# A change to a kernel

A Trainium2 kernel in Tile. Each change is traced through the code before it is run; then its result is given, and at the end why.

## The reference

~~~python
import jax, jax.numpy as jnp
from jax import lax
import numpy as np
D_MODEL = 1024
BATCH = 1
SEQ = 1024
DEPTH = 1
GRID_W = 64
Q_BLOCK = 128
ROPE_THETA = 10000.0
EPS = 1e-6
H_A = 8
QK_NOPE = 64
QK_ROPE = 32
V_DIM_A = 64
Q_LORA = 256
KV_LORA = 128
H_B = 8
KV_B = 2
HD_B = 64
D_FF = 4 * D_MODEL
PLE_DIM = 256
IN_SPLITS = [Q_LORA, KV_LORA + QK_ROPE, H_B * HD_B, KV_B * HD_B, KV_B * HD_B, D_MODEL, D_MODEL]
D_IN = sum(IN_SPLITS)
kernel_name = "hybrid_mla_axial_gqa_gated_block"
def rmsnorm(x, g):
    xf = x.astype(jnp.float32)
    y = xf * lax.rsqrt(jnp.mean(xf * xf, axis=-1, keepdims=True) + EPS)
    return (y * g.astype(jnp.float32)).astype(x.dtype)
def rope_angles(pos, dim):
    inv = ROPE_THETA ** (-jnp.arange(0, dim, 2, dtype=jnp.float32) / dim)
    return pos.astype(jnp.float32)[:, None] * inv[None, :]
def apply_rope(x, ang):
    cos = jnp.cos(ang)[None, :, None, :].astype(x.dtype)
    sin = jnp.sin(ang)[None, :, None, :].astype(x.dtype)
    x1, x2 = jnp.split(x, 2, axis=-1)
    return jnp.concatenate([x1 * cos - x2 * sin, x1 * sin + x2 * cos], axis=-1)
def blocked_attention(q, k, v):
    B, S, Hk, G, dk = q.shape
    nb = S // Q_BLOCK
    qb = q.reshape(B, nb, Q_BLOCK, Hk, G, dk).transpose(1, 0, 2, 3, 4, 5)
    def one_block(qblk):
        s = jnp.einsum("bqhgd,bkhd->bhgqk", qblk, k).astype(jnp.float32)
        pr = jax.nn.softmax(s, axis=-1).astype(v.dtype)
        return jnp.einsum("bhgqk,bkhd->bqhgd", pr, v)
    o = lax.map(one_block, qb)
    return o.transpose(1, 0, 2, 3, 4, 5).reshape(B, S, Hk * G, v.shape[-1])
def setup_inputs(seed: int = 0) -> dict:
    key = jax.random.key(seed)
    ks = jax.random.split(key, 24)
    f32 = jnp.float32
    def w(k, shape, fan_in):
        return jax.random.normal(k, shape, f32) * (fan_in ** -0.5)
    def gain(k, shape):
        return 1.0 + 0.05 * jax.random.normal(k, shape, f32)
    L = DEPTH
    return {
        "x": jax.random.normal(ks[0], (BATCH, SEQ, D_MODEL), f32),
        "p": jax.random.normal(ks[1], (DEPTH, BATCH, SEQ, PLE_DIM), f32),
        "g_mix": gain(ks[2], (L, D_MODEL)),
        "w_in": w(ks[3], (L, D_MODEL, D_IN), D_MODEL),
        "g_qa": gain(ks[4], (L, Q_LORA)),
        "w_qb": w(ks[5], (L, Q_LORA, H_A * (QK_NOPE + QK_ROPE)), Q_LORA),
        "g_kva": gain(ks[6], (L, KV_LORA)),
        "w_kvb": w(ks[7], (L, KV_LORA, H_A * (QK_NOPE + V_DIM_A)), KV_LORA),
        "g_qn": gain(ks[8], (L, HD_B)),
        "g_kn": gain(ks[9], (L, HD_B)),
        "w_oa": w(ks[10], (L, H_A * V_DIM_A, D_MODEL), H_A * V_DIM_A),
        "w_ob": w(ks[11], (L, H_B * HD_B, D_MODEL), H_B * HD_B),
        "w_o": w(ks[12], (L, D_MODEL, D_MODEL), D_MODEL),
        "g_mlp": gain(ks[13], (L, D_MODEL)),
        "w_up": w(ks[14], (L, D_MODEL, D_FF), D_MODEL),
        "w_down": w(ks[15], (L, D_FF, D_MODEL), D_FF),
        "g_ple": gain(ks[16], (L, D_MODEL)),
        "w_ple_gate": w(ks[17], (L, D_MODEL, D_MODEL), D_MODEL),
        "w_ple": w(ks[18], (L, PLE_DIM, D_MODEL), PLE_DIM),
        "g_final": gain(ks[19], (D_MODEL,)),
    }
def reference(x, p, g_mix, w_in, g_qa, w_qb, g_kva, w_kvb, g_qn, g_kn, w_oa, w_ob, w_o,
              g_mlp, w_up, w_down, g_ple, w_ple_gate, w_ple, g_final):
    B, S, D = x.shape
    ROWS = S // GRID_W
    t = jnp.arange(S)
    row = jnp.broadcast_to(jnp.arange(ROWS)[:, None], (ROWS, GRID_W)).reshape(-1)
    col = jnp.broadcast_to(jnp.arange(GRID_W)[None, :], (ROWS, GRID_W)).reshape(-1)
    ang_1d = rope_angles(t, QK_ROPE)
    ang_row = rope_angles(row, HD_B // 2)
    ang_col = rope_angles(col, HD_B // 2)
    split_idx = list(np.cumsum(IN_SPLITS)[:-1])
    scale_a = (QK_NOPE + QK_ROPE) ** -0.5
    scale_b = HD_B ** -0.5
    for i in range(DEPTH):
        h = rmsnorm(x, g_mix[i])
        z = jnp.einsum("bsd,de->bse", h, w_in[i])
        q_lat, kv_lat, qb, kb, vb, gate_a, gate_b = jnp.split(z, split_idx, axis=-1)
        cq = rmsnorm(q_lat, g_qa[i])
        qa = jnp.einsum("bsr,re->bse", cq, w_qb[i]).reshape(B, S, H_A, QK_NOPE + QK_ROPE)
        qa_nope, qa_rope = jnp.split(qa, [QK_NOPE], axis=-1)
        qa_rope = apply_rope(qa_rope, ang_1d)
        c_kv, k_pe = jnp.split(kv_lat, [KV_LORA], axis=-1)
        c_kv = rmsnorm(c_kv, g_kva[i])
        k_pe = apply_rope(k_pe[:, :, None, :], ang_1d)
        kva = jnp.einsum("bsr,re->bse", c_kv, w_kvb[i]).reshape(B, S, H_A, QK_NOPE + V_DIM_A)
        ka_nope, va = jnp.split(kva, [QK_NOPE], axis=-1)
        qa_full = (jnp.concatenate([qa_nope, qa_rope], axis=-1) * scale_a)[:, :, :, None, :]
        ka_full = jnp.concatenate([ka_nope, jnp.broadcast_to(k_pe, (B, S, H_A, QK_ROPE))], axis=-1)
        oa = blocked_attention(qa_full, ka_full, va).reshape(B, S, H_A * V_DIM_A)
        ya = jnp.einsum("bse,ed->bsd", oa, w_oa[i])
        qb = rmsnorm(qb.reshape(B, S, H_B, HD_B), g_qn[i])
        kb = rmsnorm(kb.reshape(B, S, KV_B, HD_B), g_kn[i])
        vb = vb.reshape(B, S, KV_B, HD_B)
        qr, qc = jnp.split(qb, 2, axis=-1)
        qb = jnp.concatenate([apply_rope(qr, ang_row), apply_rope(qc, ang_col)], axis=-1)
        kr, kc = jnp.split(kb, 2, axis=-1)
        kb = jnp.concatenate([apply_rope(kr, ang_row), apply_rope(kc, ang_col)], axis=-1)
        qb = (qb * scale_b).reshape(B, S, KV_B, H_B // KV_B, HD_B)
        ob = blocked_attention(qb, kb, vb).reshape(B, S, H_B * HD_B)
        yb = jnp.einsum("bse,ed->bsd", ob, w_ob[i])
        merged = jax.nn.sigmoid(gate_a) * ya + jax.nn.sigmoid(gate_b) * yb
        x = x + jnp.einsum("bsd,de->bse", merged, w_o[i])
        h2 = rmsnorm(x, g_mlp[i])
        u = jax.nn.relu(jnp.einsum("bsd,df->bsf", h2, w_up[i]))
        x = x + jnp.einsum("bsf,fd->bsd", u * u, w_down[i])
        h3 = rmsnorm(x, g_ple[i])
        gate = jax.nn.sigmoid(jnp.einsum("bsd,de->bse", h3, w_ple_gate[i]))
        x = x + gate * jnp.einsum("bsk,kd->bsd", p[i], w_ple[i])
    return rmsnorm(x, g_final)
_drawn_inputs = setup_inputs
def setup_inputs(seed=0):
    import zlib
    import numpy as np
    out = dict(_drawn_inputs(seed))
    spreads = {}
    factors = {'g_mix': 8.0,
     'g_qa': 8.0,
     'g_kva': 8.0,
     'g_qn': 8.0,
     'g_kn': 8.0,
     'g_ple': 200.0,
     'g_mlp': 5.852,
     'p': 3.418,
     'w_ple_gate': 4.874,
     'w_ple': 3.408}
    for name, (base, spread) in spreads.items():
        noise = np.random.default_rng([zlib.crc32(name.encode()), seed]).standard_normal(out[name].shape)
        drawn = base * np.exp(spread * noise) if base else spread * noise
        out[name] = __import__('jax').numpy.asarray(drawn.astype(out[name].dtype))
    for name, factor in factors.items():
        out[name] = (out[name] * factor).astype(out[name].dtype)
    return out
~~~

## The kernel

This version passes the check below. Parts that the changes do not touch are left out, as marked.

~~~python
from contextlib import ExitStack
import numpy as np
import concourse.bass as bass
from concourse import mybir
from concourse.masks import make_identity
from concourse._compat import with_exitstack
# ... lines 7 to 12 stand in the diff
PSUM = bass.MemoryType.PSUM
P = 128
S = 1024
D = 1024
NS = S // P
# ... lines 18 to 31 stand in the diff
QL, KVL = 256, 128
HB, KVB, HDB = 8, 2, 64
DFF = 4096
PLE = 256
C_KV = QL
# ... lines 37 to 44 stand in the diff
                        cos_a, sin_a, cos_b, sin_b, out):
    nc = tc.nc
    pe, act, dve, pool = nc.tensor, nc.scalar, nc.vector, nc.gpsimd
    x, p, out = x[0], p[0, 0], out[0]
    w_in, w_qb, w_kvb, w_oa, w_ob, w_o = w_in[0], w_qb[0], w_kvb[0], w_oa[0], w_ob[0], w_o[0]
    w_up, w_down, w_ple_gate, w_ple = w_up[0], w_down[0], w_ple_gate[0], w_ple[0]
    cpool = ctx.enter_context(tc.tile_pool(name="cpool", bufs=1))
# ... lines 52 to 59 stand in the diff
        return bpool.tile(shape, dt, tag="big", name=name)
    def bank(name):
        return psB.tile([P, 512], F32, tag="b1", name=name)
    def bank2(name):
        t = psA.tile([P, 2, 512], F32, tag="b2", name=name)
        return t.rearrange("p a b -> p (a b)")
    def raw_tile(name, shape):
        return wpool.tile(shape, F32, tag="raw", name=f"raw_{name}")
    def load_split(name, src, shape, pool_=None, tag="w", eng=dve):
        q = wpool if pool_ is None else pool_
        raw = raw_tile(name, shape)
        for dst, s in src(raw):
            nc.sync.dma_start(dst, s)
        hi = q.tile(shape, F32R, tag=tag + "H", name=f"hi_{name}")
        act.copy(hi, raw)
        lo = q.tile(shape, F32R, tag=tag + "L", name=f"lo_{name}")
        eng.tensor_tensor(lo, raw, hi.bitcast(F32), ALU.subtract)
        return hi, lo
    def w_tile(name, w, r0, nr, c0, ncol, **kw):
        def src(raw):
            return [(raw, w[r0:r0 + nr * P, c0:c0 + ncol].rearrange("(k p) c -> p k c", p=P))]
        return load_split(name, src, [P, nr, ncol], **kw)
    def mm3(ps, pairs):
        n = len(pairs)
        for i, (ah, al, bh, bl) in enumerate(pairs):
            pe.matmul(ps, ah, bh, start=(i == 0), stop=False)
            pe.matmul(ps, ah, bl, start=False, stop=False)
            pe.matmul(ps, al, bh, start=False, stop=(i == n - 1))
    ident = cpool.tile([P, P], F32, name="ident")
# ... lines 89 to 101 stand in the diff
    gkva_b = zp.tile([P, KVL], F32, name="gkva_b", bufs=1)
    gqn_b = zp.tile([P, HDB], F32, name="gqn_b", bufs=1)
    gkn_b = zp.tile([P, HDB], F32, name="gkn_b", bufs=1)
    cosb = zp.tile([P, NS, HDB], F32, name="cosb", bufs=1)
    sinb = zp.tile([P, NS, HDB], F32, name="sinb", bufs=1)
    def gain(q, name, src):
        t = q.tile([P, D], F32, tag="gain", name=name, bufs=1)
        nc.sync.dma_start(t, src.broadcast_to([P, D]))
        return t
    def rstd(name, ssq, n, dim):
        v = tp.tile([P, 8], F32, tag="var", name=f"v_{name}", bufs=4)
        dve.tensor_scalar(v[:, :n], ssq, 1.0 / dim, EPS, op0=ALU.mult, op1=ALU.add)
# ... lines 114 to 118 left out
        act.activation(scratch, src, AF.Square, accum_out=ssq)
        return rstd(name, ssq, 1, dim)
    def norm_rows(name, src, xn, scratch, g, spread=False):
# ... lines 122 to 127 left out
    def norm_cols(name, xn, dh, dl, c0, pair=True):
# ... lines 129 to 137 left out
    def rope_b(name, rows, g, s, nh):
# ... lines 139 to 144 left out
        r = rstd(name, ssq[:, :nh], nh, HDB)
        dve.tensor_tensor(r3, r3, r[:, :nh].unsqueeze(2).broadcast_to([P, nh, HDB]), ALU.mult)
        dve.tensor_tensor(r3, r3, g.unsqueeze(1).broadcast_to([P, nh, HDB]), ALU.mult)
        t1 = zp.tile([P, 512], F32, tag="rc", name=f"t1_{name}", bufs=1)
        dve.tensor_tensor(t1[:, :w].rearrange("p (h c) -> p h c", h=nh), r3,
                          cosb[:, s].unsqueeze(1).broadcast_to([P, nh, HDB]), ALU.mult)
        t2 = zp.tile([P, 512], F32, tag="rb", name=f"t2_{name}", bufs=1)
        q5 = rows.rearrange("p (h a t c) -> p h a t c", h=nh, a=2, t=2)
        t5 = t2[:, :w].rearrange("p (h a t c) -> p h a t c", h=nh, a=2, t=2)
        sb = sinb[:, s].rearrange("p (a t c) -> p a t c", a=2, t=2)
        for a in range(2):
            dve.tensor_tensor(t5[:, :, a], q5[:, :, a, ::-1, :],
# ... lines 157 to 170 stand in the diff
    hH = [big(f"hH{h}", [P, NK, 512]) for h in range(2)]
    hL = [big(f"hL{h}", [P, NK, 512]) for h in range(2)]
    za = big("za", [P, NS, NA], F32)
    def row_mm(name, s, ws, ncol):
        ps = bank(f"z_{name}_{s}")
        h, sl = s // 4, slice((s % 4) * P, (s % 4 + 1) * P)
        mm3(ps[:, :ncol], [(hH[h][:, k, sl], hL[h][:, k, sl]) + ws(k) for k in range(NK)])
        return ps
    def quad(name, w, c0, **kw):
        t = [w_tile(f"{name}_{j}", w, 4 * P * j, 4, c0, 256, **kw) for j in range(2)]
        return lambda k: (t[k // 4][0][:, k % 4], t[k // 4][1][:, k % 4])
    def chunk_a(s):
        act.copy(za[:, s], row_mm("a", s, lambda k: (aH[:, k], aL[:, k]), NA)[:, :NA])
    gmix_b = None
    for s in range(NS):
        xt = zp.tile([P, D], F32, tag="xs", name=f"x{s}", bufs=3)
        nc.sync.dma_start(xt, x[s * P:(s + 1) * P, :])
        if s == 0:
            gmix_b = gain(zp, "gmix_b", g_mix)
        junk = zp.tile([P, D], BF16, tag="junk", name=f"junk{s}", bufs=1)
        norm_rows(f"mix{s}", xt, xt, junk, gmix_b)
        norm_cols(f"mix{s}", xt, hH[s // 4], hL[s // 4], (s % 4) * P, pair=s > 0)
        for u in range(2 * s, 2 * s + 2) if s < 2 else ():
            ks = slice(2 * u, 2 * u + 2)
            raw = zp.tile([P, 2, NA], F32, tag=("zH", "zL")[u % 2], name=f"raw_a{u}")
            nc.sync.dma_start(raw, w_in[2 * u * P:(2 * u + 2) * P, 0:NA].rearrange("(k p) c -> p k c", p=P))
            act.copy(aH[:, ks], raw)
            (dve if u < 2 else pool).tensor_tensor(aL[:, ks], raw, aH[:, ks].bitcast(F32), ALU.subtract)
        if s > 0:
            chunk_a(s - 1)
    for t, src in ((gqa_b, g_qa), (gkva_b, g_kva), (gqn_b, g_qn), (gkn_b, g_kn)):
        nc.sync.dma_start(t, src.broadcast_to(list(t.shape)))
# ... lines 203 to 214 stand in the diff
        rope_a(f"kpe{s}", kpe_rows[:, s:s + 1], za[:, s, C_KV + KVL:NA].unsqueeze(1), s, 1)
        for nm, c0, w, g in (("cq", 0, QL, gqa_b), ("ck", C_KV, KVL, gkva_b)):
            v = za[:, s, c0:c0 + w]
            junk = zp.tile([P, D], BF16, tag="junk", name=f"junk{nm}{s}", bufs=1)
            r = row_rstd(f"{nm}{s}", v, junk[:, :w], w)
            dve.scalar_tensor_tensor(v, v, r[:, 0:1], g, op0=ALU.mult, op1=ALU.mult)
    def lat_cols(s):
        pt = bank(f"ct{s}")
        for k in range(3):
            pe.transpose(pt[:, k * P:(k + 1) * P], za[:, s, k * P:(k + 1) * P], ident)
        v = pt[:, :256].rearrange("p (k s) -> p k s", k=2)
        sl = slice(s * P, (s + 1) * P)
        act.copy(cq[:, 0:2, sl], v)
        act.copy(ckvH[:, sl], pt[:, 256:384])
        sub(cq[:, 2:4, sl], v, cq[:, 0:2, sl])
        sub(ckvL[:, sl], pt[:, 256:384], ckvH[:, sl])
    for s in range(NS):
        ps = row_mm("k", s, wk, 256)
# ... lines 233 to 239 stand in the diff
        wq = quad(f"qb{j}", w_in, C_QB + 256 * j, **kw)
        for s in range(NS):
            act.copy(qb_rows[:, s, 256 * j:256 * (j + 1)], row_mm(f"qb{j}", s, wq, 256)[:, :256])
            if j == 0:
                lat_cols(s)
            else:
                rope_b(f"kb{s}", kb_rows[:, s], gkn_b, s, KVB)
    Kb = big("Kb", [P, 4, S])
    def prep_kb(h):
        pt = bank(f"kbt{h}")
        for i in range(4):
            pe.transpose(pt[:, i * P:(i + 1) * P], kb_rows[:, 4 * h + i], ident)
        sl = slice(512 * h, 512 * (h + 1))
        for v in range(KVB):
            a, b = slice(64 * v, 64 * v + 64), slice(64 - 64 * v, 128 - 64 * v)
            act.copy(Kb[a, 2 * v, sl], pt[a])
# ... lines 256 to 283 stand in the diff
            for i in range(4):
                pe.transpose(pt[:, i * P:(i + 1) * P], qb_rows[:, 4 * h + i, 128 * j:128 * (j + 1)], ident)
            yield
            sl = slice(512 * h, 512 * (h + 1))
            for v in range(2):
                a, b = slice(64 * v, 64 * v + 64), slice(64 - 64 * v, 128 - 64 * v)
# ... lines 290 to 321 stand in the diff
                KT = big("KT", [P, 4, S])
            pt = bank(f"kpt{h}")
            for i in range(4):
# ... lines 325 to 331 stand in the diff
                sub(KT[NOPE:QKA, 2 * j + 1, sl], pt[:ROPE], kp)
        def prep_qT(hd, h):
            w = 2 * (hd % 2)
            sl = slice(512 * h, 512 * (h + 1))
            pt = bank(f"qat{hd}_{h}")
            for i in range(4):
                pe.transpose(pt[:QKA, i * P:(i + 1) * P], qa_rows[hd // 4][:, 4 * h + i, hd % 4], ident)
            yield
            act.mul(QT[:QKA, w, sl], pt[:QKA], SCALE_A)
            dve.scalar_tensor_tensor(QT[:QKA, w + 1, sl], pt[:QKA], SCALE_A, QT[:QKA, w, sl].bitcast(F32),
# ... lines 342 to 351 stand in the diff
        def scores(hd, ps, sl):
            for n in range(2):
                ks = slice(512 * n, 512 * (n + 1))
                if hd < HB:
                    q = QT[:, 2 * ((hd // 2) % 2) + hd % 2, sl]
                    kv = hd // (HB // KVB)
                    pe.matmul(ps[:, ks], q, Kb[:, 2 * kv, ks], start=True, stop=False)
                    pe.matmul(ps[:, ks], q, Kb[:, 2 * kv + 1, ks], start=False, stop=True)
                else:
                    w = 2 * (hd % 2)
                    mm3(ps[:, ks], [(QT[:QKA, w, sl], QT[:QKA, w + 1, sl], KT[:QKA, w, ks], KT[:QKA, w + 1, ks])])
        def values(hd, kt):
# ... lines 364 to 380 stand in the diff
            pt = bank(f"rst{e}_{h}")
            pe.transpose(pt[:8, :P], rs, ident)
            rt = ap.tile([8, P], F32, tag="rt", name=f"rt{e}_{h}", bufs=1)
# ... lines 384 to 543 stand in the diff
        gmlp_b = gain(op, "gmlp_b", g_mlp)
        for h in range(2):
            for n in range(4):
                cs = slice(256 * n, 256 * (n + 1))
                ws = quad(f"wo{h}_{n}", w_o, 256 * n, **({"pool_": op, "tag": "z"} if n % 2 else {}))
                for s in range(4):
                    xr = op.tile([P, 256], F32, tag="xr", name=f"xr{h}_{n}_{s}", bufs=4)
                    r0 = (4 * h + s) * P
                    nc.sync.dma_start(xr, x[r0:r0 + P, cs])
                    ps = bank(f"wo{h}_{n}_{s}")
                    sl = slice(s * P, (s + 1) * P)
# ... lines 555 to 562 left out
    qp = ctx.enter_context(tc.tile_pool(name="qp", bufs=1, reuse_waits="tile"))
    epw = ctx.enter_context(tc.tile_pool(name="epw", bufs=2, reuse_waits="tile"))
# ... lines 565 to 567 left out
    with tc.tile_pool(name="fp", bufs=2, reuse_waits="tile") as fp:
        for b in range(NB):
            u2 = big(f"u2_{b}", [P, 2, 2, S])
            wu = [w_tile(f"up{2 * b + j}", w_up, 0, NK, (2 * b + j) * P, P) for j in range(2)]
            for h, j in ((0, 0), (0, 1), (1, 0), (1, 1)) if b == 0 else ((0, 0), (1, 0), (0, 1), (1, 1)):
                f = 2 * b + j
                wh, wl = wu[j]
# ... lines 575 to 601 left out
            for s in range(NS):
                ps = bank2(f"dn{b}_{s}")
                sl = slice(s * P, (s + 1) * P)
                for n in range(2):
                    cs = slice(512 * n, 512 * (n + 1))
                    mm3(ps[:, cs], [(u2[:, 0, j, sl], u2[:, 1, j, sl], ws[j][0][:, 0, cs], ws[j][1][:, 0, cs])
                                    for j in range(2)])
                xs = X[s // 4][:, s % 4]
# ... lines 610 to 618 left out
    ep = ctx.enter_context(tc.tile_pool(name="ep", bufs=2, reuse_waits="tile"))
    fss = epw.tile([P, NS, 4], F32, name="fss", bufs=1)
    gfin_b = gain(ep, "gfin_b", g_final.unsqueeze(0))
    for h in range(2):
        for n in range(4):
            cs = slice(256 * n, 256 * (n + 1))
            wp = w_tile(f"wp{h}_{n}", w_ple, 0, 2, 256 * n, 256, pool_=epw, tag="p", eng=pool)
            ws = quad(f"pg{h}_{n}", w_ple_gate, 256 * n, eng=pool, **({"pool_": ep, "tag": "z"} if n % 2 else {}))
            for s in range(4):
                sl = slice(s * P, (s + 1) * P)
                st = slice((4 * h + s) * P, (4 * h + s + 1) * P)
                pp = bank(f"pp{h}_{n}_{s}")
# ... lines 631 to 639 left out
                if n == 3:
                    xs = X[h][:, s]
# ... lines 642 to 649 left out
_INS = ['x', 'p', 'g_mix', 'w_in', 'g_qa', 'w_qb', 'g_kva', 'w_kvb', 'g_qn', 'g_kn', 'w_oa', 'w_ob', 'w_o',
# ... lines 651 to 669 left out
def kernel(**inputs):
# ... lines 671 to 675 left out
    src = {n: np.ascontiguousarray(inputs[n]) for n in _INS}
    src.update(_tables())
    for name, a in src.items():
        arrays[f"in_{name}_dram"] = a
        args.append(nc.dram_tensor(f"in_{name}_dram", a.shape, mybir.dt.from_np(a.dtype), kind="ExternalInput").ap())
    for i, (shape, dtype) in enumerate(_OUTS):
        dt = mybir.dt.from_np(np.dtype(dtype))
        args.append(nc.dram_tensor(f"out_{i}_dram", shape, dt, kind="ExternalOutput").ap())
# ... lines 684 to 687 left out
~~~

## The check

Each version is built for the chip and then run in the instruction-level simulator with its race detector on. The run must end, and the outputs must be finite and agree with the reference within bounds. A version can fail by a data race, a semaphore race, a deadlock, NaN or inf, wrong values, a read of memory that it has not written, or a refusal by the build. The simulator fills memory that was never written with NaN and refuses most reads of bytes that still belong to an earlier tile. Tile gives a tile its slot at its first write; tiles of one tag take their slots in the order in which the code first writes them, while other ready work may be reordered; a deadlock over slots is found when the kernel is built.

## Change 1, to the kernel above

~~~diff
--- before.py
+++ after.py
@@ -7,6 +7,8 @@
 F32 = mybir.dt.float32
 F32R = mybir.dt.float32r
 BF16 = mybir.dt.bfloat16
+F16 = mybir.dt.float16
+U32 = mybir.dt.uint32
 AF = mybir.ActivationFunctionType
 ALU = mybir.AluOpType
 AX = mybir.AxisListType
@@ -18,14 +20,31 @@
 NK = D // P
 GRID_W = 64
 THETA = 10000.0
-EP = 6
-O7 = 1
 SPR = 0
 LATE = 2
-PB = 2
-OT = 4
-NOLAG, TRA, SOFF = 0, 1, 0
-SP = [0, 1, 2, 4]
+EB = 3
+HB_ = 4
+NPT = 3
+REV = 1
+STF = 1
+SA = 2
+AVB = 0
+OA = 2
+SPL = [19, 20, 21, 22, 23, 24, 25, 26, 27, 27, 28, 28, 29, 30]
+MA = 1
+Q0 = 4
+SPLIT = 1
+HX = 640
+LX = 768
+GL = 2
+G0 = 1
+QB = 4
+TD = [3]
+HE = [1, 0, 1, 0]
+LE = [1, 1, 0, 1]
+OT = 2
+SOFF = 3
+SP = [0, 4]
 EPS = 1e-6
 HA, NOPE, ROPE, DVA = 8, 64, 32, 64
 QKA = NOPE + ROPE
@@ -37,8 +56,8 @@
 C_QB = QL + KVL + ROPE
 C_KB = C_QB + HB * HDB
 C_GATE = C_KB + 2 * KVB * HDB
-SCALE_A = float(QKA) ** -0.5
-SCALE_B = float(HDB) ** -0.5
+SCALE_A = -float(QKA) ** -0.5
+SCALE_B = -float(HDB) ** -0.5
 @with_exitstack
 def hybrid_block_kernel(ctx: ExitStack, tc, x, p, g_mix, w_in, g_qa, w_qb, g_kva, w_kvb, g_qn, g_kn,
                         w_oa, w_ob, w_o, g_mlp, w_up, w_down, g_ple, w_ple_gate, w_ple, g_final,
@@ -52,8 +71,12 @@
     wpool = ctx.enter_context(tc.tile_pool(name="wpool", bufs=2))
     bpool = ctx.enter_context(tc.tile_pool(name="bpool", bufs=8))
     tp = ctx.enter_context(tc.tile_pool(name="tp", bufs=2))
-    psA = ctx.enter_context(tc.tile_pool(name="psA", bufs=2, space=PSUM))
-    psB = ctx.enter_context(tc.tile_pool(name="psB", bufs=4, space=PSUM))
+    pstack = ctx.enter_context(ExitStack())
+    def psum_pools(name, na, nb):
+        pstack.close()
+        return [pstack.enter_context(tc.tile_pool(name=f"ps{x}{name}", bufs=n, space=PSUM, reuse_waits="tile"))
+                for x, n in (("A", na), ("B", nb))]
+    psA, psB = psum_pools("z", 2, 4)
     def sub(o, a, b):
         dve.tensor_tensor(o, a, b.bitcast(F32), ALU.subtract)
     def big(name, shape, dt=F32R):
@@ -89,13 +112,20 @@
     make_identity(nc, ident)
     mhalf = cpool.tile([P, 8], F32, name="mhalf")
     pool.memset(mhalf, -0.5)
+    phalf = cpool.tile([P, 1], F32, name="phalf")
+    pool.memset(phalf, 0.5)
     cosa = cpool.tile([P, NS, 2, 16], F32, name="cosa")
     sina = cpool.tile([P, NS, 2, 16], F32, name="sina")
+    kpe_rows = cpool.tile([P, NS, ROPE], F32, name="kpe_rows")
     sums = cpool.tile([P, HA + HB, NS], F32, name="sums")
-    kpe_rows = cpool.tile([P, NS, ROPE], F32, name="kpe_rows")
+    gmax = cpool.tile([P, 2], F32, name="gmax")
+    back = cpool.tile([P, 6], F32, name="back")
     gates_d = tc.dram_tile([16, P, S], F32, name="gates_d")
     rs_d = tc.dram_tile([8, 2, 2, 512], F32, name="rs_d")
-    o_d = tc.dram_tile([8, 2, 2, 2, 64, 512], F32, name="o_d")
+    o_d = tc.dram_tile([4, 2, P, 512], F32, name="o_d")
+    vstack = ctx.enter_context(ExitStack())
+    vp = vstack.enter_context(tc.tile_pool(name="vp", bufs=1, reuse_waits="tile"))
+    Vb = vp.tile([P, NS, KVB, HDB * 2], F16, name="Vb")
     zstack = ctx.enter_context(ExitStack())
     zp = zstack.enter_context(tc.tile_pool(name="zp", bufs=2, reuse_waits="tile"))
     gqa_b = zp.tile([P, QL], F32, name="gqa_b", bufs=1)
@@ -157,14 +187,31 @@
                               sb[:, a].unsqueeze(1).broadcast_to([P, nh, 2, 16]), ALU.mult)
         pool.tensor_tensor(rows, t1[:, :w], t2[:, :w], ALU.add)
     def rope_a(name, dst, src, s, nh):
-        t1 = tp.tile([P, 4, 32], F32, tag="rd", name=f"a1_{name}")
-        t2 = tp.tile([P, 4, 32], F32, tag="re", name=f"a2_{name}")
+        t1 = tp.tile([P, 4, 32], F32, tag="rd", name=f"a1_{name}", bufs=1)
+        t2 = tp.tile([P, 4, 32], F32, tag="re", name=f"a2_{name}", bufs=1)
         s4 = src.rearrange("p h (t c) -> p h t c", t=2)
         cb = cosa[:, s].unsqueeze(1).broadcast_to([P, nh, 2, 16])
         sb = sina[:, s].unsqueeze(1).broadcast_to([P, nh, 2, 16])
         dve.tensor_tensor(t1[:, :nh].rearrange("p h (t c) -> p h t c", t=2), s4, cb, ALU.mult)
         dve.tensor_tensor(t2[:, :nh].rearrange("p h (t c) -> p h t c", t=2), s4[:, :, ::-1, :], sb, ALU.mult)
         pool.tensor_tensor(dst, t1[:, :nh], t2[:, :nh], ALU.add)
+    def value_scale(name, cols, unit, n, dst):
+        m = len(cols)
+        ps = bank2(f"vs_{name}")
+        for k, c in enumerate(cols):
+            pe.transpose(ps[:, k * P:(k + 1) * P], c, ident)
+        q = tp.tile([P, 4], F32, tag="vq", name=f"vq_{name}")
+        act.activation(ps[:, :m * P], ps[:, :m * P], AF.Square, accum_out=q[:, 0:1])
+        dve.tensor_tensor(q[:, 0:1], q[:, 0:1], gmax[:, unit:unit + 1], ALU.mult)
+        dve.tensor_scalar(q[:, 0:1], q[:, 0:1], float(n), 1e-30, op0=ALU.mult, op1=ALU.max)
+        pool.tensor_tensor(q[:, 1:2], q[:, 0:1], phalf, ALU.pow)
+        dve.tensor_scalar(q[:, 2:3].bitcast(U32), q[:, 1:2].bitcast(U32), 0x7f800000, None, op0=ALU.bitwise_and)
+        dve.tensor_scalar(dst, q[:, 2:3], 2.0 ** -14, None, op0=ALU.mult)
+        dve.tensor_scalar(q[:, 3:4], q[:, 2:3], 2.0 ** -14, None, op0=ALU.mult)
+        dve.reciprocal(q[:, 0:1], q[:, 3:4])
+        row = bank(f"vr_{name}")[:, :P]
+        pe.transpose(row, q[:, 0:1].broadcast_to([P, P]), ident)
+        return row
     NA = QL + KVL + ROPE
     aH = big("aH", [P, NK, NA])
     aL = big("aL", [P, NK, NA])
@@ -203,12 +250,32 @@
     for t, src in ((cosa, cos_a), (sina, sin_a), (cosb, cos_b), (sinb, sin_b)):
         nc.sync.dma_start(t, src)
     dve.tensor_scalar(gqn_b, gqn_b, SCALE_B, None, op0=ALU.mult)
-    wk = quad("k", w_in, C_KB, eng=pool)
+    for i, g in enumerate((gmix_b, gkva_b)):
+        dve.tensor_reduce(gmax[:, i:i + 1], g, axis=AX.X, op=ALU.max, apply_absolute_value=True)
+    dve.tensor_tensor(gmax, gmax, gmax, ALU.mult)
+    raws = [raw_tile(f"k_{j}", [P, 4, 256]) for j in range(2)]
+    for j in range(2):
+        nc.sync.dma_start(raws[j], w_in[4 * P * j:4 * P * (j + 1), C_KB:C_KB + 256].rearrange("(k p) c -> p k c", p=P))
     chunk_a(NS - 1)
-    ckv = big("ckv", [P, 4, S])
+    vrow = value_scale("b", [raws[k // 4][:, k % 4, P:2 * P] for k in range(NK)], 0, D, back[:, 0:1])
+    act.copy(back[64:128, 1:2], back[64:128, 0:1])
+    act.copy(back[0:64, 1:2], back[64:128, 0:1])
+    act.copy(back[64:128, 0:1], back[0:64, 0:1])
+    wkt = []
+    for j in range(2):
+        v = raws[j][:, :, P:2 * P]
+        dve.tensor_tensor(v, v, vrow.unsqueeze(1).broadcast_to([P, 4, P]), ALU.mult)
+        hi = wpool.tile([P, 4, 256], F32R, tag="wH", name=f"hi_k{j}")
+        act.copy(hi, raws[j])
+        lo = wpool.tile([P, 4, 256], F32R, tag="wL", name=f"lo_k{j}")
+        pool.tensor_tensor(lo, raws[j], hi.bitcast(F32), ALU.subtract)
+        wkt.append((hi, lo))
+    def wk(k):
+        return wkt[k // 4][0][:, k % 4], wkt[k // 4][1][:, k % 4]
+    ckv = big("ckv", [P, 3, S])
     ckvH, ckvL = ckv[:, 0], ckv[:, 1]
-    Vb = ckv[:, 2:4].rearrange("p a b -> p (a b)").rearrange("p (t v c) -> p t v c", t=NS, v=KVB)
     kb_rows = zp.tile([P, NS, KVB * HDB], F32, tag="gain", name="kb_rows", bufs=1)
+    kv_k = ckv[:, 2].rearrange("p (a b) -> p a b", a=4)
     cq = big("cq", [P, 4, S])
     qb_rows = big("qb_rows", [P, NS, HB * HDB], F32)
     def lat_rows(s):
@@ -233,7 +300,7 @@
         act.copy(kb_rows[:, s], ps[:, 0:128])
         v = ps[:, 128:256].rearrange("p (v c) -> p v c", v=KVB)
         act.copy(Vb[:, s, :, 0:64], v)
-        sub(Vb[:, s, :, 64:128], v, Vb[:, s, :, 0:64])
+        dve.tensor_tensor(Vb[:, s, :, 64:128], v, Vb[:, s, :, 0:64], ALU.subtract)
         lat_rows(s)
     for j in range(2):
         kw = {"pool_": zp, "tag": "z", "eng": pool} if j == 0 else {"eng": pool}
@@ -256,28 +323,70 @@
             act.copy(Kb[b, 2 * v, sl], pt[a])
             sub(Kb[a, 2 * v + 1, sl], pt[a], Kb[a, 2 * v, sl])
             sub(Kb[b, 2 * v + 1, sl], pt[a], Kb[a, 2 * v, sl])
-    gw, gt = {}, {}
+    qa_rows, Va, kvw = [None, None], [None, None], [None, None]
+    qbw = [None, None]
+    def prep_qa(g, s, **kw):
+        if s == 0:
+            qa_rows[g] = big(f"qa_rows{g}", [P, NS, 4, QKA], F32)
+            qbw[g] = w_tile(f"qb_{g}", w_qb, 0, 2, 384 * g, 384, **kw)
+        wh, wl = qbw[g]
+        ps = bank(f"qa{g}_{s}")
+        sl = slice(s * P, (s + 1) * P)
+        mm3(ps[:, :384], [(cq[:, k, sl], cq[:, 2 + k, sl], wh[:, k], wl[:, k]) for k in range(2)])
+        yield
+        v = ps[:, :384].rearrange("p (h c) -> p h c", h=4)
+        act.copy(qa_rows[g][:, s, :, 0:NOPE], v[:, :, 0:NOPE])
+        rope_a(f"qa{g}_{s}", qa_rows[g][:, s, :, NOPE:QKA], v[:, :, NOPE:QKA], s, 4)
+    def prep_va(g, s):
+        if s == 0:
+            if g == 0:
+                both = big("Va", [P, 2, NS, 4, 128], F16)
+                Va[:] = [both[:, i] for i in range(2)]
+            raw = raw_tile(f"kvb_{g}", [P, 2, 4, 64])
+            kv4 = w_kvb[:, 512 * g:512 * (g + 1)].rearrange("p (h t c) -> p t h c", h=4, t=2)
+            for t in range(2):
+                nc.sync.dma_start(raw[:, t], kv4[:, t])
+            for i in range(2):
+                v = raw[:, 1, 2 * i:2 * i + 2]
+                row = value_scale(f"a{g}{i}", [v.rearrange("p h c -> p (h c)")], 1, KVL, back[:, 2 + 2 * g + i:3 + 2 * g + i])
+                dve.tensor_tensor(v, v, row.rearrange("p (h c) -> p h c", h=2), ALU.mult)
+            hi, lo = (zp.tile([P, 4, 64], F32R, tag=t, name=f"{t}_kvb{g}") for t in ("zH", "zL"))
+            kh, kl = (kv_k[:, 2 * g + i].rearrange("p (h c) -> p h c", h=4) for i in range(2))
+            for a, b, t in ((hi, lo, 1), (kh, kl, 0)):
+                act.copy(a, raw[:, t])
+                sub(b, raw[:, t], a)
+            kvw[g] = [kh, kl, hi, lo]
+        vh, vl = kvw[g][2:]
+        ps = bank(f"va{g}_{s}")
+        v = ps[:, :256].rearrange("p (h c) -> p h c", h=4)
+        sl = slice(s * P, (s + 1) * P)
+        mm3(v, [(ckvH[:, sl], ckvL[:, sl], vh, vl)])
+        yield
+        act.copy(Va[g][:, s, :, 0:64], v)
+        dve.tensor_tensor(Va[g][:, s, :, 64:128], v, Va[g][:, s, :, 0:64], ALU.subtract)
     def gate(d, h, q, tag, bufs):
-        if d not in gw:
-            gw[d] = w_tile(f"g{d}", w_in, 0, NK, C_GATE + d * P, P)
-            gt[d] = q.tile([P, S], F32, tag=tag, name=f"gst{d}", bufs=bufs)
-        wh, wl = gw[d]
+        wh, wl = w_tile(f"g{d}_{h}", w_in, 0, NK, C_GATE + d * P, P)
         ps = bank(f"gt{d}_{h}")
         mm3(ps, [(wh[:, k], wl[:, k], hH[h][:, k], hL[h][:, k]) for k in range(NK)])
-        act.activation(gt[d][:, 512 * h:512 * (h + 1)], ps, AF.Sigmoid)
-        if h == 1:
-            nc.sync.dma_start(gates_d[d], gt[d])
-    for d in range(14):
-        for h in range(2):
-            gate(d, h, zp, "xs", 3)
+        t = q.tile([P, 512], F32, tag=tag, name=f"gst{d}_{h}", bufs=bufs)
+        act.activation(t, ps, AF.Sigmoid)
+        nc.sync.dma_start(gates_d[d, :, 512 * h:512 * (h + 1)], t)
+    for d in range(16):
+        gate(d, 0, zp, "xs", 3)
         if d < NS:
             rope_b(f"qb{d}", qb_rows[:, d], gqn_b, d, HB)
         if d in (3, 4):
             prep_kb(d - 3)
+    under = [prep_va(g, t) for g in range(2) for t in range(NS)]
+    for d in range(16 - GL):
+        gate(d, 1, zp, "xs", 3)
+        for t in [under.pop(0) for _ in range(min(len(under), 2))] if d >= G0 else ():
+            next(t)
+            next(t, None)
     zstack.close()
+    psA, psB = psum_pools("a", SA, 8 - 2 * SA - AVB)
+    psV = pstack.enter_context(tc.tile_pool(name="psV", bufs=AVB, space=PSUM, reuse_waits="tile")) if AVB else psB
     QT = KT = None
-    qa_rows, Va, kvw = [None, None], [None, None], [None, None]
-    o_last = None
     with tc.tile_pool(name="ap", bufs=2, reuse_waits="tile") as ap:
         def prep_qb(j, h):
             pt = bank(f"qbt{j}_{h}")
@@ -290,32 +399,6 @@
                 slot = 2 * (j % 2) + v
                 act.copy(QT[a, slot, sl], pt[a])
                 sub(QT[b, slot, sl], pt[a], QT[a, slot, sl])
-        qbw = [None, None]
-        def prep_qa(g, s):
-            if s == 0:
-                qa_rows[g] = big(f"qa_rows{g}", [P, NS, 4, QKA], F32)
-                qbw[g] = w_tile(f"qb_{g}", w_qb, 0, 2, 384 * g, 384)
-            wh, wl = qbw[g]
-            ps = bank(f"qa{g}_{s}")
-            sl = slice(s * P, (s + 1) * P)
-            mm3(ps[:, :384], [(cq[:, k, sl], cq[:, 2 + k, sl], wh[:, k], wl[:, k]) for k in range(2)])
-            yield
-            v = ps[:, :384].rearrange("p (h c) -> p h c", h=4)
-            act.copy(qa_rows[g][:, s, :, 0:NOPE], v[:, :, 0:NOPE])
-            rope_a(f"qa{g}_{s}", qa_rows[g][:, s, :, NOPE:QKA], v[:, :, NOPE:QKA], s, 4)
-        def prep_va(g, s):
-            if s == 0:
-                Va[g] = big(f"Va{g}", [P, NS, 4, 128])
-                kh, kl = w_tile(f"kvb_{g}", w_kvb, 0, 1, 512 * g, 512)
-                kvw[g] = [t[:, 0].rearrange("p (h c) -> p h c", h=4) for t in (kh, kl)]
-            kh, kl = kvw[g]
-            ps = bank(f"va{g}_{s}")
-            v = ps[:, :256].rearrange("p (h c) -> p h c", h=4)
-            sl = slice(s * P, (s + 1) * P)
-            mm3(v, [(ckvH[:, sl], ckvL[:, sl], kh[:, :, 64:128], kl[:, :, 64:128])])
-            yield
-            act.copy(Va[g][:, s, :, 0:64], v)
-            sub(Va[g][:, s, :, 64:128], v, Va[g][:, s, :, 0:64])
         def prep_kpe(h):
             nonlocal KT
             if h == 0:
@@ -325,7 +408,7 @@
                 pe.transpose(pt[:ROPE, i * P:(i + 1) * P], kpe_rows[:, 4 * h + i], ident)
             yield
             sl = slice(512 * h, 512 * (h + 1))
-            kp = ap.tile([ROPE, 512], F32R, tag="ph", name=f"kp{h}", bufs=PB)
+            kp = ap.tile([ROPE, 512], F32R, tag="ot", name=f"kp{h}", bufs=OT)
             act.copy(kp, pt[:ROPE])
             for j in range(2):
                 act.copy(KT[NOPE:QKA, 2 * j, sl], pt[:ROPE])
@@ -342,10 +425,10 @@
                                      op0=ALU.mult, op1=ALU.subtract)
         def prep_kT(hd, h):
             w, j = 2 * (hd % 2), hd % 4
-            kh, kl = kvw[hd // 4]
+            kh, kl = kvw[hd // 4][:2]
             sl = slice(512 * h, 512 * (h + 1))
             pk = bank(f"kat{hd}_{h}")
-            mm3(pk[:NOPE], [(kh[:, j, 0:64], kl[:, j, 0:64], ckvH[:, sl], ckvL[:, sl])])
+            mm3(pk[:NOPE], [(kh[:, j], kl[:, j], ckvH[:, sl], ckvL[:, sl])])
             yield
             act.copy(KT[:NOPE, w, sl], pk[:NOPE])
             sub(KT[:NOPE, w + 1, sl], pk[:NOPE], KT[:NOPE, w, sl])
@@ -364,17 +447,32 @@
             if hd < HB:
                 return Vb[:, kt, hd // (HB // KVB)]
             return Va[(hd - HB) // 4][:, kt, (hd - HB) % 4]
-        tiles = {g: [] for g in range(2 * (HA + HB) + 1)}
         def softmax_tile(g, i):
             hd, qt = g // 2, 4 * (g % 2) + i
             ps = bank2(f"s{hd}_{qt}")
             scores(hd, ps, slice(qt * P, (qt + 1) * P))
             mx = ap.tile([P, 1], F32, tag="mx", name=f"mx{hd}_{qt}", bufs=4)
-            dve.reduce_max(mx, ps, axis=AX.X, negate=True)
-            yield
-            e = ap.tile([P, S], F32, tag="P", name=f"p{hd}_{qt}", bufs=8)
-            act.activation(e, ps, AF.Exp, bias=mx, scale=1.0, accum_out=sums[:, hd, qt:qt + 1])
-            tiles[g].append(e)
+            e = ap.tile([P, S], F32, tag="P", name=f"p{hd}_{qt}", bufs=EB)
+            dve.tensor_scalar(e, ps, 1.0, 3e38, op0=ALU.mult, op1=ALU.min, accum_out=mx)
+            yield
+            act.activation(e, e, AF.Exp, bias=mx, scale=-1.0, accum_out=sums[:, hd, qt:qt + 1])
+            yield
+            hl = ap.tile([P, 2, S], F16, tag="hl", name=f"hl{hd}_{qt}", bufs=HB_)
+            if SPLIT:
+                act.copy(hl[:, 0, :HX], e[:, :HX])
+                dve.tensor_copy(hl[:, 0, HX:], e[:, HX:])
+                pool.tensor_tensor(hl[:, 1, :LX], e[:, :LX], hl[:, 0, :LX], ALU.subtract)
+                dve.tensor_tensor(hl[:, 1, LX:], e[:, LX:], hl[:, 0, LX:], ALU.subtract)
+            else:
+                if HE[(4 * g + i) % len(HE)]:
+                    act.copy(hl[:, 0], e)
+                else:
+                    dve.tensor_copy(hl[:, 0], e)
+                (pool if LE[(4 * g + i) % len(LE)] else dve).tensor_tensor(hl[:, 1], e, hl[:, 0], ALU.subtract)
+            yield
+            dst = PT[(2 * g + i // 2) % NPT].rearrange("p n k q -> p (n k) q")
+            nc.sync.dma_start(dst[:, :, (i % 2) * P:(i % 2 + 1) * P],
+                              hl.rearrange("p n k -> p (n k)"), transpose=True)
         def finish_pair(e, h):
             rs = ap.tile([P, 8], F32, tag="rs", name=f"rs{e}_{h}", bufs=1)
             dve.reciprocal(rs.rearrange("p (a b) -> p a b", a=2), sums[:, 2 * e:2 * e + 2, 4 * h:4 * h + 4])
@@ -384,160 +482,155 @@
             act.copy(rt, pt[:8, :P])
             nc.sync.dma_start(rs_d[e, h].rearrange("a (b c) -> (a b) c", c=P), rt)
         osp = [None, None]
+        o_pair = {}
         def split_o(e, h):
             n, i = e // 4, e % 4
             if osp[n] is None:
                 osp[n] = (big(f"oH{n}", [P, 4, S]), big(f"oL{n}", [P, 4, S]))
             sl = slice(512 * h, 512 * (h + 1))
-            kw = {"tag": "P", "bufs": 8} if e >= EP else {"tag": "ot", "bufs": OT}
-            bc = ap.tile([P, 512], F32, name=f"bc{e}_{h}", **kw)
+            if e < 4:
+                o = ap.tile([P, 512], F32, tag="oa", bufs=OA, name=f"oa{e}_{h}")
+                nc.sync.dma_start(o, o_d[e, h])
+            else:
+                o = o_pair[e][:, sl]
+            bc = ap.tile([P, 512], F32, tag="oa", name=f"bc{e}_{h}", bufs=OA)
             nc.sync.dma_start(bc, rs_d[e, h].unsqueeze(1).broadcast_to([2, 64, 512]))
-            if e < 7 or O7 == 0:
-                o, o2 = (ap.tile([P, 512], F32, name=f"{x}{e}_{h}", **kw) for x in ("oa", "ob"))
-                nc.sync.dma_start(o, o_d[e, h, 0].rearrange("j r c -> (j r) c"))
-                nc.sync.dma_start(o2, o_d[e, h, 1].rearrange("j r c -> (j r) c"))
-                pool.tensor_tensor(o, o, o2, ALU.add)
-            else:
-                o = o_last[:, sl]
             (dve if e == 7 else pool).tensor_tensor(o, o, bc, ALU.mult)
             yield
             oh, ol = osp[n]
-            act.copy(oh[:, i, sl], o)
-            sub(ol[:, i, sl], o, oh[:, i, sl])
-        def transposed(g, kt):
-            tr = bank(f"tr{g}_{kt}")
-            for i in range(4):
-                pe.transpose(tr[:, i * P:(i + 1) * P], tiles[g][i][:, kt * P:(kt + 1) * P], ident)
-            ph = ap.tile([P, 512], F32R, tag="ph", name=f"ph{g}_{kt}", bufs=PB)
-            act.copy(ph, tr)
-            pl = ap.tile([P, 512], F32R, tag="pl", name=f"pl{g}_{kt}", bufs=PB)
-            sub(pl, tr, ph)
-            return ph, pl
-        def finish_group(g, av):
+            u = back[:, e // 2:e // 2 + 1] if e < 4 else back[:, e - 2:e - 1]
+            act.mul(oh[:, i, sl], o, u)
+            dve.scalar_tensor_tensor(ol[:, i, sl], o, u, oh[:, i, sl].bitcast(F32), op0=ALU.mult, op1=ALU.subtract)
+        def finish_group(g, half, av):
             hd, h = g // 2, g % 2
-            yield
-            t = ap.tile([P, 512], F32, tag="ot", name=f"ot_{g}", bufs=OT)
-            if hd < 14 or O7 == 0:
-                act.copy(t, av)
-                nc.sync.dma_start(o_d[hd // 2, h, :, hd % 2], t)
-            else:
-                nonlocal o_last
-                if o_last is None:
-                    o_last = ap.tile([P, S], F32, tag="P", name="o_last", bufs=8)
-                row = 64 * (hd % 2)
-                a, b = slice(row, row + 64), slice(64 - row, 128 - row)
-                ov = o_last[a, 512 * h:512 * (h + 1)]
-                act.copy(t[a], av[b])
-                dve.tensor_tensor(ov, av[a], t[a], ALU.add)
-            if hd % 2 == 1:
-                finish_pair(hd // 2, h)
+            e = hd // 2
+            yield
+            t = ap.tile([P, 256], F32, tag="ot", name=f"ot_{g}_{half}", bufs=OT)
+            if e not in o_pair:
+                o_pair[e] = wpool.tile([P, S], F32, tag=("wH", "wL")[e % 2], name=f"o{e}")
+            row = 64 * (hd % 2)
+            a, b = slice(row, row + 64), slice(64 - row, 128 - row)
+            c0 = 512 * h + 256 * half
+            act.copy(t[a], av[b, :256])
+            dve.tensor_tensor(o_pair[e][a, c0:c0 + 256], av[a, :256], t[a], ALU.add)
+            if hd % 2 == 1 and half == 1:
+                if e < 4:
+                    nc.sync.dma_start(o_d[e, h], o_pair[e][:, 512 * h:512 * (h + 1)])
+                finish_pair(e, h)
         NG = 2 * (HA + HB)
         fill = {g: [] for g in range(NG)}
         for j in range(1, HB // 2):
-            fill[4 * j - 2] += [prep_qb(j, h) for h in range(2)]
-        fill[12] += [prep_kpe(h) for h in range(2)]
+            fill[max(0, 4 * j - QB)] += [prep_qb(j, h) for h in range(2)]
+        fill[11] += [prep_kpe(h) for h in range(2)]
         for hd in range(HA):
-            fill[14 + 2 * hd] += [prep_kT(hd, 0), prep_kT(hd, 1), prep_qT(hd, 0), prep_qT(hd, 1)]
-        todo = ([prep_qa(g, s) for g in range(2) for s in range(NS)]
-                + [prep_va(g, s) for g in range(2) for s in range(NS)])
-        for g in range(NG):
-            while todo and len(fill[g]) < 4:
+            fill[12 + 2 * hd] += [prep_kT(hd, 0), prep_kT(hd, 1)]
+            fill[13 + 2 * hd] += [prep_qT(hd, 0), prep_qT(hd, 1)]
+        todo = [prep_qa(1, s) for s in range(NS)]
+        for n in range(Q0, NS):
+            fill[(n - Q0) // 3].append(prep_qa(0, n))
+        for g in range(8, NG):
+            for n in range(min(len(todo), TD[min(g, len(TD) - 1)])):
                 fill[g].append(todo.pop(0))
         for n in range(14):
-            fill[25 + n // 2].append(split_o(n // 2, n % 2))
+            fill[SPL[n]].append(split_o(n // 2, n % 2))
         later = []
-        def begin(task, now=False):
+        def begin(task):
             next(task)
-            if now or NOLAG:
-                next(task, None)
-            else:
-                later.append(task)
+            later.append(task)
         def settle():
-            for task in later:
-                next(task, None)
-            later.clear()
-        for d in (14, 15):
-            gate(d, 0, ap, "P", 8)
+            new = []
+            for t in later[::-1] if REV else later:
+                if next(t, True) is not True:
+                    new.append(t)
+            later[:] = new[::-1] if REV else new
+        def step(n):
+            if n < 4 * NG:
+                begin(softmax_tile(n // 4, n % 4))
         QT = big("QT", [P, 4, S])
+        PT = big("PT0", [P, 2, 2, NS, 256], F16)
+        PT = [PT[:, i] for i in range(2)]
+        PT += [ap.tile([P, 2, NS, 256], F16, name=f"PT{i}", bufs=1) for i in range(2, NPT)]
         for h in range(2):
             begin(prep_qb(0, h))
         settle()
-        gate(14, 1, ap, "P", 8)
-        begin(softmax_tile(0, 0))
-        begin(softmax_tile(0, 1))
+        gate(14, 1, ap, "ot", OT)
+        step(0)
+        step(1)
         settle()
-        gate(15, 1, ap, "P", 8)
-        for i in (2, 3):
-            begin(softmax_tile(0, i))
-        settle()
-        for i in range(SOFF):
-            begin(softmax_tile(1, i))
-        if TRA:
-            ahead = transposed(0, 0)
+        gate(15, 1, ap, "ot", OT)
+        for n in range(2, 4 + SOFF):
+            settle()
+            step(n)
+            if n - 2 < Q0:
+                begin(prep_qa(0, n - 2))
+        done = 4 + SOFF
         for g in range(NG):
             hd = g // 2
-            av = bank(f"av{g}")
-            for kt in range(NS):
-                if TRA:
-                    now = ahead
-                    if kt + 1 < NS:
-                        ahead = transposed(g, kt + 1)
-                    elif g + 1 < NG:
-                        ahead = transposed(g + 1, 0)
-                    settle()
-                else:
-                    now = transposed(g, kt)
+            av = None
+            nf = len(fill[g])
+            for t in range(2 * NS):
+                half, kt = t // NS, t % NS
+                if kt == 0:
+                    av = psV.tile([P, 256], F32, tag="av", name=f"av{g}_{half}") if AVB else bank(f"av{g}_{half}")
+                old, later[:] = list(later), []
+                if not STF:
+                    later[:] = old
                     settle()
                 if kt in SP:
-                    n = SP.index(kt) + SOFF
-                    sg, si = (g + 1, n) if n < 4 else (g + 2, n - 4)
-                    if sg < NG:
-                        begin(softmax_tile(sg, si))
-                elif fill[g]:
+                    step(done)
+                    done += 1
+                if STF:
+                    new, later[:] = list(later), old
+                    settle()
+                    later.extend(new)
+                while len(fill[g]) > nf * (2 * NS - 1 - t) // (2 * NS):
                     begin(fill[g].pop(0))
-                pe.matmul(av, values(hd, kt), now[0], start=(kt == 0), stop=False)
-                pe.matmul(av, values(hd, kt), now[1], start=False, stop=(kt == NS - 1))
-            for f in fill[g]:
-                begin(f)
-            begin(finish_group(g, av))
-        settle()
+                for n in range(2):
+                    pe.matmul(av[:, :256], values(hd, kt), PT[(2 * g + half) % NPT][:, n, kt],
+                              start=(kt + n == 0), stop=(kt + n == NS))
+                if kt == NS - 1:
+                    begin(finish_group(g, half, av))
+        while later:
+            settle()
         for h in range(2):
             begin(split_o(7, h))
         settle()
+    vstack.close()
+    psA, psB = psum_pools("m", 2, 4)
     mH = [None, None]
     mL = [None, None]
-    with tc.tile_pool(name="mp", bufs=2, reuse_waits="tile") as mp:
+    with tc.tile_pool(name="mp", bufs=3, reuse_waits="tile") as mp:
         for h in range(2):
             mH[h] = big(f"mH{h}", [P, NK, 512])
             mL[h] = big(f"mL{h}", [P, NK, 512])
-        for d in range(NK):
-            cs = slice(d * P, (d + 1) * P)
-            def src(raw):
-                return [(raw[:, 0], w_ob[:, cs].rearrange("(e p) c -> p e c", p=P)),
-                        (raw[:, 1], w_oa[:, cs].rearrange("(e p) c -> p e c", p=P))]
-            wh, wl = load_split(f"ow{d}", src, [P, 2, 4, P])
-            ga = mp.tile([P, S], F32, tag="ga", name=f"ga{d}")
-            nc.sync.dma_start(ga, gates_d[d])
-            gb = mp.tile([P, S], F32, tag="gb", name=f"gb{d}")
-            nc.sync.dma_start(gb, gates_d[8 + d])
-            us = {}
-            for n, gg in ((0, gb), (1, ga)):
-                if d % 2 == 0:
-                    pp = bank2(f"y{d}_{n}")
-                    ys = [pp[:, 0:512], pp[:, 512:1024]]
-                else:
-                    ys = [bank(f"y{d}_{n}_{h}") for h in range(2)]
-                oh, ol = osp[n]
+        us = {}
+        def mix(d, n):
+            wh, wl = w_tile(f"ow{d}_{n}", (w_ob, w_oa)[n], 0, 4, d * P, P, pool_=mp, tag="ow")
+            gg = mp.tile([P, S], F32, tag="gg", name=f"gg{d}_{n}", bufs=4)
+            nc.sync.dma_start(gg, gates_d[8 * (1 - n) + d])
+            if n == 0:
+                pp = bank2(f"y{d}_{n}")
+                ys = [pp[:, 0:512], pp[:, 512:1024]]
+            else:
+                ys = [bank(f"y{d}_{n}_{h}") for h in range(2)]
+            oh, ol = osp[n]
+            for h in range(2):
+                sl = slice(512 * h, 512 * (h + 1))
+                mm3(ys[h], [(wh[:, e], wl[:, e], oh[:, e, sl], ol[:, e, sl]) for e in range(4)])
+                u = mp.tile([P, 512], F32, tag=f"u{n}", name=f"u{d}_{n}_{h}", bufs=2 * MA + 2 if n == 0 else 2)
+                dve.tensor_tensor(u, ys[h], gg[:, sl], ALU.mult)
+                us[d, n, h] = u
+        for i in range(NK + MA):
+            if i < NK:
+                mix(i, 0)
+            d = i - MA
+            if d >= 0:
+                mix(d, 1)
                 for h in range(2):
-                    sl = slice(512 * h, 512 * (h + 1))
-                    mm3(ys[h], [(wh[:, n, e], wl[:, n, e], oh[:, e, sl], ol[:, e, sl]) for e in range(4)])
-                    u = mp.tile([P, 512], F32, tag=f"u{n}", name=f"u{d}_{n}_{h}")
-                    dve.tensor_tensor(u, ys[h], gg[:, sl], ALU.mult)
-                    us[n, h] = u
-            for h in range(2):
-                pool.tensor_tensor(us[0, h], us[0, h], us[1, h], ALU.add)
-                act.copy(mH[h][:, d], us[0, h])
-                sub(mL[h][:, d], us[0, h], mH[h][:, d])
+                    u = us[d, 0, h]
+                    pool.tensor_tensor(u, u, us[d, 1, h], ALU.add)
+                    act.copy(mH[h][:, d], u)
+                    sub(mL[h][:, d], u, mH[h][:, d])
     X = [big(f"X{h}", [P, 4, D], F32) for h in range(2)]
     h2H, h2L = [], []
     with tc.tile_pool(name="op", bufs=2, reuse_waits="tile") as op:
~~~

### Trace

1. The hunks in order.
 - Constants: `NPT = 3`, `SOFF = 3`, `SP = [0, 4]`, `EB = 3`, `HB_ = 4`. `SCALE_A` and `SCALE_B` become negative.
 - PSUM pools become reopenable (`psum_pools`). `Vb` moves to pool `vp` in F16; `gmax` and `back` are added.
 - `value_scale` gives each V column a power of two, applied to the weights and undone in `split_o`.
 - `ckv` shrinks to 3 rows, with `kv_k` in row 2. The definitions of `prep_qa` and `prep_va` move ahead of attention, and `prep_va` also runs there; `gate` runs all of h=0 first.
 - `softmax_tile` becomes four stages ending in a DMA transpose into the ring `PT`, replacing the TensorE `transposed`.
 - `finish_group` works on 256-column halves and collects in `o_pair` (tags `wH`/`wL`). A new fill schedule follows.
 - The output mix is split into `mix(d, n)`.

2. Softmax sign. Queries carry a negative scale, so `ps` holds -s. `op0=ALU.mult, op1=ALU.min, accum_out=mx` is intended to leave min(-s) = -max(s) in `mx`. Then `AF.Exp, bias=mx, scale=-1.0` gives exp(s - max). Both score paths are negated: B through `gqn_b`, A through `act.mul(QT..., SCALE_A)` and its residual. The signs agree.

3. Value scale. For `"b"`, eight transposes fill `bank2` (1024 columns), and Square with `accum_out` gives one sum per V column. `back` column 0 holds v=0 in rows 0-63 and v=1 in rows 64-127. The first two copies make column 1 all v=1, and the third makes column 0 all v=0. `split_o` takes column `e // 2` for e<4: e=0,1 are heads 0-3, KV head 0, so this matches. For e=4..7, `e - 2` is 2..5, and `prep_va` writes `2 + 2 * g + i`, also 2..5. The bitwise operation keeps the exponent, and the reciprocal of a power of two undoes it. GpSimd's `pow` reads and writes only SBUF, consistent with the Trainium skill's PSUM page, which gives that engine no PSUM access.

4. Do the eight `big` slots suffice? Before the gates the live tiles are hH0, hH1, hL0, hL1, ckv, cq, qb_rows and Kb.
 - The h=0 gate loop ends the use of hH0 and hL0, whose slots go to Va and QT. `gate(15, 1)` ends hH1 and hL1, whose slots go to qa_rows0 and PT0.
 - PT0 is 2·2·8·256·2 = 16,384 bytes, the same as [P,4,S] F32. Va is also 16,384.
 - qa_rows1 (g=8) follows `prep_qb(3, h)`, placed earlier in the same fill list, so it gets qb_rows. KT (g=11) gets cq, whose last reader begins in g=10.
 - oH0 and oL0 (g=19) get Kb and qa_rows0: the two `prep_qT(3, h)` precede `split_o(0,0)` in that list. oH1 and oL1 (g=27) get ckv and qa_rows1 in the same way.
 No cycle appears here.

5. PSUM pools: z uses 2·2+4 = 8 banks; a uses 4+(8-4) = 8; m uses 8. The accumulation in `av` has `start` only at kt=n=0. `kt + n == NS` holds only at kt=7, n=1. The flags are right.

6. QT reuse: `prep_qb(2)` begins in g=4. Slots 0 and 1 were last read for tiles up to n=15, and `step` reaches 15 at g=2. `prep_qT(0)` at g=13 follows tile 47, issued at g=10. `prep_kT(hd)` in g=12+2hd follows tile 55+8hd, issued at t=0 of that group. These close by program order.

7. The transpose: `hl` viewed as [128, 2048] F16 goes to sixteen 128-column blocks, and the offset `(i % 2) * P` is 0 or 256 bytes. The Trainium skill's DMA page wants HWDGE, a 2-byte type, an SBUF destination and 32-byte alignment; the line meets these. All transposes go through `nc.sync`, so the corruption that page describes between two transposing streams does not arise.

8. Is ring `PT` deep enough? The writer uses `PT[(2 * g + i // 2) % NPT]`: tile n = 4g+i belongs to unit n//2, slot (n//2)%3. The reader of (g, half) uses unit 2g+half, slot (2g+half)%3. While half-group u is read, only units u, u+1 and u+2 have distinct slots, so tiles beyond 2u+5 must not yet be written.

9. By hand: a tile begins with scores, then needs three settles: exp, split, transpose. In the prologue, `step(0)` and `step(1)` are followed by a settle. Then `for n in range(2, 4 + SOFF)` runs n=2..6, settling before each `step(n)`.
 - Tiles 0 and 1 are transposed at n=3, tile 2 at n=5, tile 3 at n=6: units 0 and 1 are ready.
 - Tile 4 has had exp and split; tile 5 has had exp; tile 6 has only begun.
 In group 0, `done` is 7. With `STF`, each t performs one settle of the old list before the matmuls.
 - t=0: tile 7 begins; tile 4 is transposed into unit 2, slot 2; tile 6 gets exp. The matmuls read PT[0], kt=0.
 - t=1: tile 5 is transposed into slot 2; tile 6 is split.
 - t=2: tile 6 (g=1, i=2) is transposed: (2·1+1)%3 = 0, so it writes PT[0], columns 0:128, all n and kt.
 - Then, still at t=2, the matmuls read `PT[(2 * g + half) % NPT][:, n, kt]` = PT[0] with kt=2, and later kt=3..7.

10. Could versioning or ordering save the old bytes? PT[0] is a fixed slice of one tile, made once by `PT = [PT[:, i] for i in range(2)]`, not a new tile per unit. The dependencies follow code order: the transpose waits for the kt=0,1 reads, and the kt=2..7 matmuls wait for the transpose. No race results; they simply read the later tile's probabilities.

11. Does the steady state recover? In half u, tiles 7+2u and 8+2u begin at kt=0 and kt=4, transposed at kt=3 and kt=7. The first belongs to unit u+3, the slot being read. The second belongs to unit u+4, the slot of unit u+1, the next to be read. For u=1, tiles 9 and 10 hit units 4 and 5, so the overlap continues. Each half contracts mixed query tiles, while `sums` is still indexed per true tile, so normalisation does not repair it.

12. Remaining places: `o_pair` has two slots per tag; o4 and o6 share `wH`, o5 and o7 `wL`, after earlier holders end. `mix` keeps `us[d, 0, h]` over one d with four `u0` buffers, which suffices for `MA = 1`. The mix indices `8 * (1 - n) + d` pair w_ob with gate_b. An SBUF total cannot be formed from the printed lines.

13. Weighing: scaling, signs, big slots and PSUM close. The ring fault is certain on every dependency-respecting schedule. It leaves finite probabilities from the wrong query rows, often of another group, in every attention head. Forecast: the build and run end, and the outputs disagree with the reference.

Verdict before the run: it gives wrong values (chance of passing: 4 in 100).

### Result

The version gave wrong values.

~~~text
output 0 (1, 1024, 1024): relative error 1.172e+00 (under 2e-2 is asked for); farthest at (0, 106, 256): -3.3313419818878174 for 2.885303258895874
~~~

## Trying a fix

Steps 8 to 11 found it. Relative error 1.172e+00 fits `PT` units being overwritten before use: tile 6 at t=2, tile 8+2u at kt=7. The worst value, at (0, 106, 256), is one consequence; the output is finite because every overwrite holds real probabilities.

~~~diff
--- before.py
+++ after.py
@@ -471,4 +471,6 @@
                 (pool if LE[(4 * g + i) % len(LE)] else dve).tensor_tensor(hl[:, 1], e, hl[:, 0], ALU.subtract)
             yield
+            for _ in range(9 if 2 * g + i // 2 >= NPT else 0):
+                yield
             dst = PT[(2 * g + i // 2) % NPT].rearrange("p n k q -> p (n k) q")
             nc.sync.dma_start(dst[:, :, (i % 2) * P:(i % 2 + 1) * P],
~~~

Nine more settles put tile 8+2u at kt=0 of half u+2, after unit u+1 is read; tile 7+2u lands at kt=4 of half u+1, tile 6 at t=11. All precede their readers; tiles 0 to 5 keep their timing. At most four `hl` tiles live, matching `HB_ = 4`, and `SOFF = 3` still protects KT. No space is added. The remaining risk is a second numerical fault hidden by this one. Chance of passing: 82 in 100.

The patched version passed the check.

The pass bears out the cause: moving only the issue point of the transposes was enough, with `NPT = 3` and `SOFF = 3` kept. It is a cure, though the patched version was not run on a chip. It gives up early transposes and holds `hl` longer. Tile 7+2u and tile 6 wait four and three settles more than the ring needs. The nine must be recounted if `SP`, `SOFF` or `NPT` changes.

## Why change 1 failed

The rule comes from the code: a ring slot may be rewritten only after the last matmul that reads its earlier unit. Before the change each `ph` and `pl` was a new pool tile, which Tile kept from its next writer until its readers were done. The fixed `PT` slices have only the order in which the code issues writes and reads. A chip executing the failing order would compute wrong values too.

The trace in hindsight. Steps 8 to 11 decided it; the slot arithmetic and the t=2 overwrite recount correctly. Step 11 is false in "Each half contracts mixed query tiles": unit u is overwritten by tiles 2u+6 and 2u+7, and tiles end at 127, so units 0 to 60 are hit and units 61, 62 and 63 are read clean; 61 of 64 halves are wrong. Every head is still hit, since head 15 owns units 60 to 63. Step 4 also counts `Kb` as live before the gates, but `prep_kb` first writes it after `gate(3, 0)`, and only then does it take its slot; the count of eight is unaffected. The doubts over the `min` accumulator, value scaling, big slots and PSUM banks are settled within the check: the patched version leaves those lines unchanged and passes. The SBUF total, left open in step 12, is settled for the build likewise.

To carry over. When a hand-indexed ring over fixed tiles replaces per-use tiles, run the schedule by hand and check that each write of unit u+N, for a ring of N units, is issued after the last read of unit u; dependency tracking keeps the code's order even when that order is wrong.
